# A change to a kernel

A Trainium2 kernel in raw Bass. Each change is traced through the code before it is run; then its result is given, and at the end why.

## The inputs

From the reference program:

~~~python
D_MODEL = 2048
BATCH = 1
SEQ = 256
DEPTH = 1
EPS = 1e-6
SSD_WIDTH = D_MODEL // 2
SSD_HEAD_DIM = 64
SSD_HEADS = SSD_WIDTH // SSD_HEAD_DIM
SSD_GROUPS = 2
SSD_STATE = 128
SSD_CONV = 4
SSD_CHUNK = 128
ATT_WIDTH = D_MODEL - SSD_WIDTH
ATT_HEAD_DIM = 128
ATT_HEADS = ATT_WIDTH // ATT_HEAD_DIM
ATT_KV_HEADS = 4
IDX_HEADS = 16
IDX_HEAD_DIM = 64
IDX_TOPK_MAX = 256
Q_BLOCK = 128
D_FF = 4 * D_MODEL
MIX_WIDTH = SSD_WIDTH + ATT_WIDTH
DT_COL_SCALE = 0.1
N_Z = SSD_WIDTH
N_BC = SSD_GROUPS * SSD_STATE
CONV_CH = SSD_WIDTH + 2 * N_BC
N_DT = SSD_HEADS
N_Q = ATT_HEADS * ATT_HEAD_DIM
N_KV = ATT_KV_HEADS * ATT_HEAD_DIM
N_QI = IDX_HEADS * IDX_HEAD_DIM
N_KI = IDX_HEAD_DIM
N_WI = IDX_HEADS
IN_SIZES = (N_Z, CONV_CH, N_DT, N_Q, N_KV, N_KV, N_QI, N_KI, N_WI)
IN_WIDTH = N_Z + CONV_CH + N_DT + N_Q + 2 * N_KV + N_QI + N_KI + N_WI
NSA_HEADS = 8
NSA_KV_GROUPS = 2
NSA_HPG = NSA_HEADS // NSA_KV_GROUPS
NSA_HEAD_DIM = 128
NSA_WIDTH = NSA_HEADS * NSA_HEAD_DIM
def setup_inputs(seed=0):
    out = dict(first_inputs(seed))
    for name, value in second_inputs(seed + 1).items():
        if name != "x":
            out[name + "_2"] = value
    return out
def setup_inputs(seed=0):
    import zlib
    import numpy as np
    out = dict(_drawn_inputs(seed))
    spreads = {}
    factors = {'conv_b': 6.872,
     'g_ssd': 4.369,
     'g_q': 8.0,
     'g_k': 8.0,
     'g_kidx': 4.367,
     'g_mlp': 3.142,
     'ln1_w_2': 8.0,
     'cmp_pe_k_2': 114.632,
     'cmp_pe_v_2': 145.752,
     'cmp_w1_k_2': 2.863,
     'cmp_w2_k_2': 3.009,
     'gdn_norm_w_2': 23.385,
     'ln2_w_2': 17.614,
     'ln_f_w_2': 21.956,
     'rel_table_2': 20.045}
    for name, (base, spread) in spreads.items():
        noise = np.random.default_rng([zlib.crc32(name.encode()), seed]).standard_normal(out[name].shape)
        drawn = base * np.exp(spread * noise) if base else spread * noise
        out[name] = jnp.asarray(drawn.astype(out[name].dtype))
    for name, factor in factors.items():
        out[name] = (out[name] * factor).astype(out[name].dtype)
    return out
~~~

## The kernel

This version passes the check below. Parts that the changes do not touch are left out, as marked.

~~~python
from contextlib import ExitStack
import numpy as np
import concourse.bass as bass
from concourse import mybir
F32 = mybir.dt.float32
F32R = mybir.dt.float32r
ALU = mybir.AluOpType
ACT = mybir.ActivationFunctionType
AX_X = mybir.AxisListType.X
P = 128
D = 2048
S = 256
KD = D // P
FF = 4 * D
EPS = 1e-6
NEG = -1e30
PICKED = -3e38
SSD_W, SSD_HEADS, SSD_GROUPS = 1024, 16, 2
# ... lines 19 to 21 left out
IDX_HEADS, IDX_DIM, TOPK = 16, 64, 64
Z_T, XBC_T, Q_T, K_T, QI_T = 8, 12, 8, 4, 8
NSA_HEADS, NSA_GROUPS = 8, 2
CMP_STRIDE, CMP_BLOCK, N_CMP, CMP_HID = 16, 32, 15, 256
# ... lines 26 to 29 left out
BLOCK = 512
# ... lines 31 to 34 left out
UNITS = 4
ARENA = 18128
X_AT = ARENA - KD * S
# ... lines 38 to 104 left out
MERGE_BEFORE = [("gate", 0, 3), ("gate", 0, 4), ("gate", 0, 5), ("proj", 0, 0), ("proj", 0, 1), ("proj", 0, 2),
                ("proj", 0, 3), ("proj", 0, 4), ("gate", 0, 6), ("proj", 0, 5), ("gate", 0, 7), ("proj", 0, 6),
                ("proj", 0, 7), ("gate", 1, 0), ("gate", 1, 1), ("gate", 1, 2)]
MERGE_BEHIND = [item for s in range(5) for item in (("proj", 1, s), ("gate", 1, s + 3))] + [
    ("proj", 1, s) for s in (5, 6, 7)]
# ... lines 110 to 127 stand in the diff
        out[name] = n
        n += counts[which]
# ... lines 130 to 133 left out
def rounds(n):
    for _ in range(n):
        yield
# ... lines 137 to 148 left out
def drain(*gens):
    for _ in together(*gens):
        pass
def split(ap, n):
    return ap.rearrange("p (a b) -> p a b", a=n)
def wide(ap, n):
    return ap.unsqueeze(2).to_broadcast([ap.shape[0], ap.shape[1], n])
def over(ap, n):
    return ap.unsqueeze(1).to_broadcast([ap.shape[0], n, ap.shape[1]])
def pair(buf, j):
    return buf[:, 2 * j * S:(2 * j + 2) * S]
def tile(buf, k):
    return buf[:, k * S:(k + 1) * S]
def weight_order(t):
    order, turns = [], []
    def add(name, first, n, in_turns=False):
        if in_turns:
            turns.append(len(order))
# ... lines 167 to 173 stand in the diff
                    ("w_out_att", 8), ("w_out_ssd", 8)):
        add(name, 0, n)
    mlp("w_up", "w_down")
# ... lines 177 to 216 left out
def build(nc, t_in, x_out, bias_rows, x_kept):
    with ExitStack() as ctx:
# ... lines 219 to 222 left out
        def sem(name):
            return ctx.enter_context(nc.semaphore(name))
# ... lines 225 to 231 left out
        ones = sb("ones", [P, P])
        vecs = sb("vecs", [P, sum(VECS.values())])
        eps = sb("eps", [P, 2])
        arena = sb("arena", [P, ARENA])
        psum = [ctx.enter_context(nc.psum_tensor(f"bank{i}", [P, 512], F32)) for i in range(8)]
        xT = arena[:, X_AT:ARENA]
        h_hi, h_lo, mix_hi, mix_lo = hn[:, 0, :], hn[:, 1, :], mix[:, 0, :], mix[:, 1, :]
        hn2, mix2, h2_hi, h2_lo, mix2_hi, mix2_lo = mix, hn, mix_hi, mix_lo, h_hi, h_lo
        def mat(name):
            i = MATS.index(name)
            return mats[:, i * P:(i + 1) * P]
        vec_at, at = {}, 0
# ... lines 244 to 248 left out
        def places(at, *sizes):
            out = []
            for n in sizes:
                assert at + n <= ARENA
                out.append(arena[:, at:at + n])
                at += n
            return out, at
# ... lines 256 to 269 left out
        (state_T, xdt0, xdt1, xds, b_tok, cb00, cb01, cb10, cb11, dec0, dec1, c_dec, ysq0, ysq1, gate_root), at = places(
            kept_1, 1024, 1024, 1024, 1024, 2 * P, P, P, P, P, 512, 512, 512, 512, 512, 512)
# ... lines 272 to 279 stand in the diff
        first_half_at = NSA_HEADS * S
        kv_raw = arena[:, first_half_at:first_half_at + 8 * S]
        bias3, gab3 = split(bias, NSA_HEADS), split(gab, 2)
        (w_cmp2, vsvw, sqc, sqd, root_2, conv_acc_2), shared_at = places(keep2, 4 * P, 1024, 512, 512, 512, 512)
        sq_2 = [sqc, sqd]
        blocks, _ = places(shared_at, CMP_BLOCK * 2 * N_CMP, CMP_BLOCK * 2 * N_CMP)
        (hid0, hid1, kcmpT, vcmp, pc0, pc1, cst, nst0, nst1), at = places(
            shared_at + 2 * 512 + 2 * 640, 4 * N_CMP, 4 * N_CMP, 2 * N_CMP, 2 * P, NSA_HEADS * 7, NSA_HEADS * N_CMP,
            3 * NSA_HEADS, 4, 4)
        assert at <= X_AT
        hid, p_cmp = [hid0, hid1], [pc0, pc1]
        blocks_r = [split(mix2[:, m, 8 * S:8 * S + CMP_BLOCK * 4 * N_CMP], CMP_BLOCK) for m in range(2)]
        hid_rows = [buf[0:4 * N_CMP, 0:CMP_HID] for buf in blocks]
        (np0, np1, npt0, npt1), _ = places(shared_at, 512, 512, 640, 640)
# ... lines 294 to 302 left out
        (state, conv_acc_3, d_all), at = places(0, HALF_HEADS * P, 512, 512)
        assert at <= first_half_at
        (eg,), at = places(keep2, HALF_HEADS * S)
# ... lines 306 to 314 left out
        (gdn_in1, gdn_z1), _ = places(at, 3 * HALF_HEADS * S, HALF_HEADS * S)
# ... lines 316 to 341 left out
        (x_tok0, x_tok1, ln_rows, tok_sq0, tok_sq1, tok_ss, tok_sum), _ = places(2816, D, D, D, BLOCK, BLOCK, 8, 2)
        x_tok, tok_sq = [x_tok0, x_tok1], [tok_sq0, tok_sq1]
        def block_of(c, n):
            return x_tok[c][:, BLOCK * n:BLOCK * (n + 1)]
# ... lines 346 to 352 left out
        for u, (p, _) in enumerate(unit_of):
# ... lines 354 to 360 left out
        unit_hi, unit_lo, unit_used = sem("unit_hi_made"), sem("unit_lo_made"), sem("unit_used")
        bank_read = [sem(f"gemm_bank_read{i}") for i in range(3)]
        norm_summed = sem("norm_summed")
        norm_root, norm_rstd = sem("norm_root"), sem("norm_rstd")
        norm_scaled, norm_hi, norm_lo = sem("norm_scaled"), sem("norm_hi"), sem("norm_lo")
        res_squared, res_gathered = sem("residual_squared"), sem("residual_gathered")
# ... lines 367 to 373 left out
        att_pe, att_dve, att_act = [[sem(f"att{c}_{n}") for c in range(2)] for n in ("pe", "dve", "act")]
        conv_near, conv_taps, conv_silu_done = sem("conv_near_taps"), sem("conv_far_taps"), sem("conv_silu")
        conv_halved, conv_tanh, z_tanh, gate_tanh = sem("conv_halved"), sem("conv_tanh"), sem("z_tanh"), sem("nsa_gates_tanh")
        x_back, x_saved, cmp2_loaded, grid_loaded, out_written = (
            sem("x_back"), sem("x_saved"), sem("w_cmp2_loaded"), sem("bias_grid_loaded"), sem("out_written"))
# ... lines 379 to 385 stand in the diff
        cmp_pe, cmp_dve, cmp_act = sem("compress_pe"), sem("compress_dve"), sem("compress_act")
        pc_logits, pc_exp, pc_dve = sem("compressed_logits"), sem("compressed_exp"), sem("compressed_dve")
        nsa_pe, nsa_dve, nsa_act = [[sem(f"nsa{c}_{n}") for c in range(2)] for n in ("pe", "dve", "act")]
# ... lines 389 to 391 left out
        tail_pe, tail_dve, tail_act = [[sem(f"delta_out{c}_{n}") for c in range(2)] for n in ("pe", "dve", "act")]
        delta_pe, delta_dve, delta_act = [[sem(f"delta{c}_{n}") for c in range(2)] for n in ("pe", "dve", "act")]
# ... lines 394 to 399 left out
        tok_turned, tok_copied = sem("x_turned"), sem("x_turned_copied")
        down_made, down_added = sem("down_first_tokens_made"), sem("down_added")
# ... lines 402 to 405 left out
        def bank_done(e, use):
            e.wait_ge(bank_read[use % 3], use // 3 + 1)
        block = ctx.enter_context(nc.Block())
        @block.tensor
        def _(e):
# ... lines 411 to 423 left out
            def products_moving(out, unit_at, o, n, x, at, m, first, last):
                hi, lo = w_hi[:, unit_at % UNITS, o:o + n], w_lo[:, unit_at % UNITS, o:o + n]
                e.matmul(out, x[:, 0, at:at + m], hi, start=first, stop=False)
                e.matmul(out, x[:, 0, at:at + m], lo, start=False, stop=False)
                return e.matmul(out, x[:, 1, at:at + m], hi, start=False, stop=last)
# ... lines 429 to 459 left out
            def project(tiles, x, first=0, k_tiles=KD, ready=None):
                nonlocal use
                for t in range(tiles):
                    yield from column(bank_free(), x, first, k_tiles, None if t else ready)
                    use += 1
                    yield
            def column_pair(x, ready, in_turn=1, at_four=None):
                nonlocal unit, use
                banks = []
                for _ in range(2):
                    banks.append(bank_free())
                    use += 1
                for k0 in range(0, KD, in_turn):
                    if k0 == 4 and at_four:
                        at_four()
                    for j in range(2):
                        for k in range(k0, k0 + in_turn):
                            if j == 0 and k % 2 == 0:
                                e.wait_ge(ready[0], ready[1][k])
                            n = unit + 2 * (k // UNIT_K) + j
                            if k % UNIT_K == 0:
                                e.wait_ge(unit_lo, n + 1)
                            done = products(banks[j], n, (k % UNIT_K) * P, P, x, k * S, k == 0, k == KD - 1)
                            if k % UNIT_K == UNIT_K - 1:
                                done.then_inc(unit_used, 1)
                unit += 4
            def project_tokens(width, n, x):
# ... lines 487 to 492 left out
                for k in range(KD):
                    if k % per_unit == 0:
                        e.wait_ge(unit_lo, unit + 1)
                    for c in range(2):
                        done = products_moving(banks[c][:, 0:n], unit, (k % per_unit) * width, n, x, k * S + c * P, P,
                                               k == 0, k == KD - 1)
                    if k % per_unit == per_unit - 1:
                        done.then_inc(unit_used, 1)
                        unit += 1
# ... lines 502 to 507 stand in the diff
            def gained_x(n):
                return xg_lo, [KD * n + k - k % 2 + 2 for k in range(KD)]
            def first_sums():
                yield from rounds(5)
                folded_norm(1)
# ... lines 513 to 516 left out
            drain(project(QI_T - 1, mix), first_sums())
            def head_sums():
# ... lines 519 to 522 left out
                for s in range(1, 7):
                    yield from rounds(4)
                    e.wait_ge(head_squared, s + 1)
                    e.matmul(psum[6][:, :], ones[:, :], sq_1[s % 2], start=True, stop=True).then_inc(head_summed, 1)
# ... lines 527 to 553 left out
            def turn_small(at_use, rows_n, bank):
# ... lines 555 to 559 left out
                src = dtwiT if rows_n == 33 else gabT
# ... lines 561 to 568 left out
            def attention(c):
                A = ATT
                yield from rounds(3 * c)
                for it, (qb, h0) in enumerate(att_batches[c::2]):
# ... lines 573 to 598 left out
                    for j in range(nh):
                        kv = (h0 + j) // 2
# ... lines 601 to 622 left out
                    done = e.transpose(psum[3][:, g * P:(g + 1) * P], tile(xbcT, 8 + g)[:, 0:P], mat("ident"))
# ... lines 624 to 675 left out
            def project_out_att():
                e.wait_ge(att_dve[0], 15)
                e.wait_ge(att_dve[1], 15)
                yield from project(KD, mix, 8, 8)
            drain(one_after_another(together(attention(0), attention(1)), ssd_prepare(),
                                    together(ssd_output(0), ssd_output(1)), ssd_gate()),
# ... lines 682 to 699 stand in the diff
                for half in range(2):
                    for j in range(2):
                        for c in range(2):
                            t = 4 * n + 2 * half + j
# ... lines 704 to 745 stand in the diff
            drain(project(6, mix2))
            stacked_column(hn2, normed(1))
            def compress_piece(m, n):
                nonlocal unit
# ... lines 750 to 754 left out
                for half in range(2):
                    e.wait_ge(unit_lo, unit + 1)
# ... lines 757 to 984 left out
                        e.transpose(bank_b[:, heads[j]], tile(nk_, j)[:, tok], mat("ident"))
                    for j in range(2):
                        done = e.transpose(bank_b[:, 256 + j * P:256 + (j + 1) * P], tile(nv_, j)[:, tok], mat("ident"))
# ... lines 988 to 1056 left out
        def _(e):
            unit = use = made = 0
            def split_to(n):
                nonlocal made
                while made < min(n, UNIT_AT["end"]):
                    p, half = unit_of[made]
                    i = made % UNITS
                    e.wait_ge(unit_hi, made + 1)
                    if made // 2 == UNIT_AT["gab"] // 2:
                        hi, w = split(w_hi[:, i, :], UNIT_K), ring[:, p % PIECES, half * UNIT:(half + 1) * UNIT]
                        e.tensor_tensor(hi[:, :, 64:104], split(w, UNIT_K)[:, :, 0:40], hi[:, :, 0:40].bitcast(F32),
                                        ALU.subtract).then_inc(unit_lo, 1)
                        made += 1
                        continue
                    e.tensor_tensor(w_lo[:, i, :], ring[:, p % PIECES, half * UNIT:(half + 1) * UNIT],
                                    w_hi[:, i, :].bitcast(F32), ALU.subtract).then_inc(unit_lo, 1)
                    made += 1
            def project(n_uses, per_use, evacuate=None):
                nonlocal unit, use
                for s in range(n_uses):
                    for i in range(per_use):
                        split_to(unit + UNITS)
                        unit += 1
                        if i == per_use - 1:
                            if evacuate:
                                e.wait_ge(unit_used, unit)
                                evacuate(s, psum[use % 3], bank_read[use % 3])
                            use += 1
                        yield
            def add_half(dst, bank, read):
                e.wait_ge(lifted, LIFTS[use])
                e.tensor_tensor(dst, dst, bank[:, 0:S], ALU.add).then_inc(read, 1)
# ... lines 1089 to 1092 left out
            def column_pair(dst):
                nonlocal unit, use
                split_to(unit + UNITS + 2)
                unit += 4
                for j in range(2):
                    add_half(tile(dst, j), psum[use % 3], bank_read[use % 3])
                    use += 1
# ... lines 1100 to 1367 left out
            def ssd_gate():
# ... lines 1369 to 1379 left out
                for g in range(2):
                    root = gate_root[:, g * S:(g + 1) * S]
                    e.wait_ge(gate_act, A[f"root{g}"])
                    e.reciprocal(root, root).then_inc(gate_dve, 1)
# ... lines 1384 to 1395 left out
            def project_out_att():
                e.wait_ge(x_back, 16)
                yield from project(16, 1, residual)
            drain(one_after_another(together(attention(0), attention(1)), ssd_prepare(),
# ... lines 1400 to 1452 stand in the diff
                            elif i > 5:
                                for t in range(4 * n + 2 * i - 16, 4 * n + 2 * i - 14):
                                    gained(t, "ln1", mix2)
                        if m and f == 3 and n > 0 and i == 4:
                            e.wait_ge(ln_loaded, 16)
                            e.wait_ge(tok_squared, 2 * n)
                            for c in range(2):
                                e.tensor_tensor(block_of(c, n - 1), block_of(c, n - 1),
                                                ln_rows[:, BLOCK * (n - 1):BLOCK * n], ALU.mult).then_inc(tok_gained, 1)
                    if b == 16:
                        e.wait_ge(tok_copied, 8)
                    for c in range(2):
                        if c == 0:
                            e.wait_ge(down_made, b + 1)
                        else:
                            e.wait_ge(unit_used, unit)
                        bank = psum[3 + 2 * (b % 2) + c][:, :]
                        if m == 0 and f == 0:
                            e.tensor_copy(block_of(c, n), bank).then_inc(down_added, 1)
                        else:
                            if m == 0:
# ... lines 1474 to 1488 stand in the diff
            for t in range(KD - 4, KD):
                gained(t, "ln1", mix2)
            column_pair(kv_raw)
            drain(project(6, 2, to_tiles(kv_raw[:, 2 * S:])), norm(1, "ln1", root_2[:, 0:S], h2_hi, h2_lo))
            drain(project(1, 2, to_rows(gabT, 104)))
            def compress_blocks(m):
                e.wait_ge(kv_scaled, 2 * m + 2)
                for g in range(2):
                    src = kcvc[:, (2 * m + g) * S:(2 * m + g + 1) * S].rearrange("p (m r) -> p r m", r=CMP_STRIDE)
# ... lines 1498 to 1726 left out
                    e.tensor_tensor(split(e_, 2), over(mat("ident"), 2), split(e_, 2), ALU.subtract).then_inc(delta_dve[c], 1)
# ... lines 1728 to 1831 left out
        def _(e):
            unit = use = made = 0
            def split_to(n):
                nonlocal made
                while made < min(n, UNIT_AT["end"]):
                    p, half = unit_of[made]
                    i = made % UNITS
                    if made >= 2:
                        e.wait_ge(piece_loaded[p % PIECES], 16 * (p // PIECES + 1))
                    if made >= UNITS:
                        e.wait_ge(unit_used, made - UNITS + 1)
                    e.copy(w_hi[:, i, :], ring[:, p % PIECES, half * UNIT:(half + 1) * UNIT]).then_inc(unit_hi, 1)
                    made += 1
            def lift(dst):
                e.wait_ge(unit_used, unit)
                e.copy(dst, psum[use % 3][0:dst.shape[0], S:2 * S]).then_inc(lifted, 1)
            def project(tiles, per_use, dst=None, func=None):
                nonlocal unit, use
                for t in range(tiles):
                    for i in range(per_use):
                        split_to(unit + UNITS)
                        unit += 1
                        if i == per_use - 1:
                            if dst is not None:
                                lift(tile(dst, t))
                            use += 1
                            if func and t > 0:
                                func(tile(dst, t - 1), use - 2)
                            if func and t == tiles - 1:
                                func(tile(dst, t), use - 1)
                        yield
            def column_pair(dst):
                nonlocal unit, use
                split_to(unit + UNITS + 2)
                unit += 4
                for j in range(2):
                    lift(tile(dst, j))
                    use += 1
# ... lines 1870 to 1974 left out
            def scoring():
                yield from rounds(3)
                for n in range(2 * QI_T):
# ... lines 1978 to 1981 left out
                    e.activation(split(relu_buf[n % 2], 2)[:, :, 0:nk], split(psum[3 + n % 2][:, :], 2)[:, :, 0:nk], ACT.Relu,
                                 scale=float(IDX_DIM) ** -0.5).then_inc(score_relu, 1)
# ... lines 1984 to 1996 left out
            def attention(c):
                A, V, W = ATT["act"], ATT["dve"], ATT["pe"]
                pr, pt, st = relu_buf[c], (pt0, pt1)[c], (st0, st1)[c]
                for it, (qb, h0) in enumerate(att_batches[c::2]):
# ... lines 2001 to 2007 left out
                    for j in range(nh):
                        done = e.activation(pr[:, j * nk:(j + 1) * nk], pr[:, j * nk:(j + 1) * nk], ACT.Exp,
                                            bias=st[:, j:j + 1], scale=1.0, accum_out=st[:, 4 + j:5 + j])
# ... lines 2011 to 2076 left out
            def ssd_gate():
                A, V = GATE["act"], GATE["dve"]
                for g in range(2):
                    for j in range(2):
                        e.wait_ge(gate_dve, V[f"zy{g}{j}"])
                        e.activation(ysq[g][j], pair(zT, 2 * g + j), ACT.Square).then_inc(gate_act, 1)
                    yield
                yield
                for g in range(2):
                    e.wait_ge(gate_pe, g + 1)
                    e.activation(gate_root[:, g * S:(g + 1) * S], psum[6 + g][:, 0:S], ACT.Sqrt, bias=eps[:, 0:1],
                                 scale=1.0 / (SSD_W // SSD_GROUPS)).then_inc(gate_act, 1)
                    for j in range(2):
                        e.wait_ge(gate_dve, V[f"g{g}{j}"])
                        e.copy(pair(mix_hi, 2 * g + j), pair(zT, 2 * g + j)).then_inc(gate_act, 1)
                    yield
            e.wait_ge(rows_written, 16)
            drain(one_after_another(together(attention(0), attention(1)), ssd_prepare(),
# ... lines 2095 to 2134 stand in the diff
                    e.activation(tok_sq[c], block_of(c, n), ACT.Square,
                                 accum_out=tok_ss[:, 4 * c + n:4 * c + n + 1]).then_inc(tok_squared, 1)
            def gained_pair(s):
                e.wait_ge(back_added, s + 1)
# ... lines 2139 to 2165 stand in the diff
                gained_pair(s)
            n_gathered += 1
            column_pair(kv_raw)
            drain(project(6, 2, kv_raw[:, 2 * S:]), norm(1, "ln1", root_2[:, 0:S], h2_hi))
            drain(project(1, 2, gabT))
            def gate_tanhs():
                e.wait_ge(small_copied, 3)
                e.activation(split(gates, 2), gab3[:, :, 0:24], ACT.Tanh, scale=0.5).then_inc(gate_tanh, 1)
                e.activation(split(beta, 2), gab3[:, :, 32:40], ACT.Tanh, scale=0.5).then_inc(gate_tanh, 1)
            def blocks_hi(m):
                e.wait_ge(blk_added, m + 1)
                e.copy(blocks_r[m][:, :, 0:2 * N_CMP], split(blocks[m], CMP_BLOCK)).then_inc(blk_hi, 1)
            def compress_rows(m):
                e.wait_ge(unit_used, unit)
                e.copy(hid_rows[m], psum[3][0:4 * N_CMP, 0:CMP_HID]).then_inc(cmp_act, 1)
            def compress_gelu(m):
                e.wait_ge(cmp_pe, 2 * m + CMP["pe"]["turned"])
                e.activation(hid[m], psum[4][:, 0:4 * N_CMP], ACT.Gelu_apprx_tanh).then_inc(cmp_act, 1)
# ... lines 2184 to 2424 left out
            for c in range(2):
                e.wait_ge(tok_summed, c + 1)
                e.activation(tok_sum[:, c:c + 1], tok_sum[:, c:c + 1], ACT.Sqrt, bias=eps[:, 0:1],
                             scale=1.0 / D).then_inc(tok_root, 1)
# ... lines 2429 to 2438 left out
        def _(e):
# ... lines 2440 to 2456 left out
            def near_taps(stage, dst, name, tiles, accs, t_buf, first, with_bias=None):
                nonlocal n_conv
                for i in range(12):
                    t, src, a, tmp = first + i, tile(dst, i), accs[i % 3], tile(t_buf, i % 2)
# ... lines 2461 to 2487 left out
            e.dma_start(xT, t_in["x"]).then_inc(x_back, 16)
# ... lines 2489 to 2491 left out
            e.dma_start(x_kept, xT).then_inc(x_saved, 16)
            e.wait_ge(x_saved, 16)
            normed(1, root_2[:, 0:S])
            for t in range(8):
                bank_done(e, USE["kv"] + t)
                e.wait_ge(norm_lo, 8 + 4 + t // 2 + 1)
                e.tensor_tensor(arena[:, X_AT + (8 + t) * S:X_AT + (9 + t) * S], tile(kv_raw, t), root_2[:, 0:S],
                                ALU.mult).then_inc(kv_scaled, 1)
            e.wait_ge(up_lo, 32)
            e.wait_ge(rows_written, 16)
            e.dma_start(bias3, grid).then_inc(grid_loaded, 16)
            e.dma_start(w_cmp2, t_in["w_cmp2"]).then_inc(cmp2_loaded, 16)
            near_taps("gdn0", gdn_in0, "conv_w2", 24, conv_accs[1], sqc, 0)
            near_taps("gdn1", gdn_in1, "conv_w2", 24, conv_accs[2], arena[:, 1536:2048], 12)
# ... lines 2506 to 2512 left out
            e.dma_start(xT, x_kept).then_inc(x_back, 16)
# ... lines 2514 to 2517 left out
        def _(e):
            def load_x(n):
                part = slice(n * KD * S // 4, (n + 1) * KD * S // 4)
                e.dma_start(xT[:, part], t_in["x"][:, part]).then_inc(x_loaded[n], 16)
# ... lines 2522 to 2541 left out
def columns(w, k_tiles=KD):
    n = w.shape[1] // P
    return np.ascontiguousarray(w.reshape(k_tiles, P, n, P).transpose(2, 1, 0, 3)).reshape(n, P, -1)
def halves(w):
    return np.ascontiguousarray(columns(w, 8).reshape(-1, 2, P, UNIT).transpose(0, 2, 1, 3)).reshape(-1, P, PIECE)
def pieces(w, width):
    return np.ascontiguousarray(w.reshape(KD, P, width).transpose(1, 0, 2).reshape(P, -1, PIECE).transpose(1, 0, 2))
# ... lines 2549 to 2556 left out
def kernel(**inputs):
# ... lines 2558 to 2563 left out
    at, cut = 0, {}
    for name, n in (("z", 1024), ("xbc", 1536), ("dt", 16), ("q", 1024), ("k", 512), ("v", 512), ("qi", 1024),
                    ("ki", 64), ("wi", 16)):
        cut[name] = w_in[:, at:at + n]
        at += n
    at = 0
    for name, n in (("nq", 1024), ("kv", 1536), ("gate", 24), ("qkv", 3072), ("gz", 1024), ("a", 8), ("b", 8),
                    ("merge", 4096)):
        cut[name] = w_in2[:, at:at + n]
        at += n
    kv = [cut["kv"][:, 256 * i:256 * i + 256] for i in range(6)]
# ... lines 2575 to 2577 left out
    conv2 = _np.concatenate([conv2[:, 1024 * m + 512 * h:1024 * m + 512 * h + 512] for h in range(2)
                             for m in range(3)], axis=1)
    cmp1 = [row_tiles(a[n][0], CMP_BLOCK).reshape(P, -1, PIECE).transpose(1, 0, 2) for n in ("cmp_w1_k_2", "cmp_w1_v_2")]
    papb = [halves(a[n][0]) for n in ("w_pa_2", "w_pb_2")]
# ... lines 2582 to 2587 stand in the diff
        g_k=channels(a["g_k"][0]), g_ki=channels(_np.concatenate([a["g_kidx"][0], a["g_kidx"][0]])),
        conv_w=channels(a["conv_w"][0]), conv_b=channels(a["conv_b"][0]),
        d_skip=channels(_np.repeat(a["d_skip"][0], 64)), dt_bias=everywhere(a["dt_bias"][0]),
# ... lines 2591 to 2594 left out
    arrays = {
# ... lines 2596 to 2602 left out
        "w_cmp2": _np.concatenate([row_tiles(a["cmp_w2_k_2"][0], 2), row_tiles(a["cmp_w2_v_2"][0], 2)], axis=1),
        "w_qi": columns(cut["qi"]),
        "w_q": columns(cut["q"]),
        "w_k": columns(cut["k"]),
        "w_v": pieces(cut["v"], 512),
        "w_xbc": columns(cut["xbc"]),
# ... lines 2609 to 2615 stand in the diff
        "w_vsvw": pieces(_np.concatenate([kv[3], kv[5]], axis=1), 512),
        "w_cmp1": _np.concatenate(cmp1),
        "w_gdn0": columns(half[0]),
        "w_gdn1": columns(half[1]),
        "w_gz0": columns(cut["gz"][:, 0:512]),
        "w_gz1": columns(cut["gz"][:, 512:1024]),
# ... lines 2622 to 2628 stand in the diff
    nc = _bacc.Bacc("TRN2", target_bir_lowering=False, num_devices=1)
    t_in, feed = {}, {}
    for name, v in arrays.items():
        v = _np.ascontiguousarray(v)
# ... lines 2633 to 2641 left out
~~~

## The check

Each version is built for the chip and then run in the instruction-level simulator with its race detector on. The run must end, and the outputs must be finite and agree with the reference within bounds. A version can fail by a data race, a semaphore race, a deadlock, NaN or inf, wrong values, a read of memory that it has not written, or a refusal by the build. The simulator fills memory that was never written with NaN and refuses most reads of bytes that still belong to an earlier tile. The race detector takes semaphore waits and drains, with what follows from them, as order. Queue order serves between TensorE's matmuls and transposes, except in the row-tile case below; on another engine it does not order a compute instruction's write after an earlier compute instruction's read, whatever the distance. It also counts as data races, when nothing orders them, two engines on one PSUM bank and 32-partition quadrant, reads included; two matmuls from different row tiles of one tiling mode into one bank and quadrant; and two Pool instructions in which different Q7 cores both read or both write the same 16 partitions, the cores being counted from each operand's start partition. A wait on an engine's compute instruction covers its earlier compute instructions. Most reads of SBUF or PSUM bytes last written under another tensor's name are refused, padding included.

## Change 1, to the kernel above

~~~diff
--- before.py
+++ after.py
@@ -110,18 +110,17 @@
 def merge_size(items):
     return 2 * len(items), sum(4 if kind == "gate" else 2 for kind, _, _ in items)
 STAGES = dict(qi=(8, 16), kidt=(1, 2), q=(8, 16), k=(4, 8), v=(2, 8), xbc=(12, 24), z=(8, 16),
-              out_att=(16, 16), out_ssd=(16, 16), mlp=(64, 256), kv=(8, 16), gab=(1, 2), nq_vsvw=(10, 40),
+              out_att=(16, 16), out_ssd=(16, 16), mlp=(0, 256), kv=(8, 16), gab=(1, 2), nq_vsvw=(10, 40),
               gdn0=(12, 24), gz0=(4, 8), merge_early=merge_size(MERGE_EARLY), gdn1=(12, 24), gz1=(4, 8),
               merge_before=merge_size(MERGE_BEFORE), merge_behind=merge_size(MERGE_BEHIND), w_o=(16, 32),
-              mlp2=(64, 256))
+              mlp2=(0, 256))
 NORM_TURNS = (17, 17)
 FOLDED = 8
 WARM_UP = 14
 LIFTED = dict(qi=range(8), kidt=range(1), q=range(8), k=range(4), xbc=range(12), z=range(8),
-              mlp=range(64), kv=range(8), gab=range(1), nq_vsvw=range(8), gdn0=range(12),
+              kv=range(8), gab=range(1), nq_vsvw=range(8), gdn0=range(12),
               gz0=range(4), merge_early=range(2 * len(MERGE_EARLY)), gdn1=range(12), gz1=range(4),
-              merge_before=range(2 * len(MERGE_BEFORE)), merge_behind=range(2 * len(MERGE_BEHIND)),
-              mlp2=range(64))
+              merge_before=range(2 * len(MERGE_BEFORE)), merge_behind=range(2 * len(MERGE_BEHIND)))
 def starts(which):
     out, n = {}, 0
     for name, counts in STAGES.items():
@@ -167,7 +166,7 @@
         order.extend(t[name][first + i] for i in range(n))
     def mlp(up, down):
         for f in range(FF // D):
-            add(up, f * KD, KD, f == 0)
+            add(up, f * KD, KD)
             add(down, f * KD, KD)
     add("w_qi", 0, QI_T, True)
     for name, n in (("w_kidt", 1), ("w_q", Q_T), ("w_k", K_T), ("w_v", 4), ("w_xbc", XBC_T), ("w_z", Z_T),
@@ -272,8 +271,9 @@
         assert at <= X_AT - (XBC_T + Z_T) * S
         xdt, cbT, dec, ysq = [xdt0, xdt1], [[cb00, cb01], [cb10, cb11]], [dec0, dec1], [[ysq0, ysq1], [dec0, dec1]]
         att_batches = [(0, 0), (0, 4), (1, 0), (1, 2), (1, 4), (1, 6)]
-        (sqa, sqb, root_m, relu_a, relu_b, relu_c), at = places(0, 512, 512, S, 512, 512, 512)
-        sq_m, relu_m = [sqa, sqb], [relu_a, relu_b, relu_c]
+        (relu0_, relu1_, root_m), _ = places(0, 2 * BLOCK, 2 * BLOCK, 2)
+        (up_turned0, up_turned1), _ = places(10240, 4 * S, 4 * S)
+        relu_m, turned_m = [relu0_, relu1_], [up_turned0, up_turned1]
         sq_total, *sq_bufs = [arena[:, X_AT - 512 * n:X_AT - 512 * (n - 1)] for n in (1, 2, 3)]
         (bias, gdn_in0, gdn_z0, gab, gates, beta), keep2 = places(
             0, NSA_HEADS * S, 3 * HALF_HEADS * S, HALF_HEADS * S, 80, 48, 16)
@@ -379,7 +379,8 @@
         prep_pe, prep_dve, prep_act = sem("ssd_prep_pe"), sem("ssd_prep_dve"), sem("ssd_prep_act")
         out_pe, out_dve, out_act = [[sem(f"ssd_out{c}_{n}") for c in range(2)] for n in ("pe", "dve", "act")]
         gate_pe, gate_dve, gate_act = sem("ssd_gate_pe"), sem("ssd_gate_dve"), sem("ssd_gate_act")
-        up_scaled, up_squared, up_hi, up_lo = sem("up_scaled"), sem("up_squared"), sem("up_hi"), sem("up_lo")
+        up_made, up_read, up_squared, up_turned, up_hi, up_lo = (
+            sem("up_first_tokens_made"), sem("up_read"), sem("up_squared"), sem("up_turned"), sem("up_hi"), sem("up_lo"))
         xg_hi, xg_lo = sem("gained_x_hi"), sem("gained_x_lo")
         gate_sigmoid, pads_cleared = sem("nsa_gates"), sem("pads_cleared")
         blk_added, blk_hi, blk_lo = sem("blocks_added"), sem("blocks_hi"), sem("blocks_lo")
@@ -502,6 +503,11 @@
                         yield
             def normed(i):
                 return norm_lo, [8 * i + k // 2 + 1 for k in range(KD)]
+            def token_norm(i):
+                e.wait_ge(res_gathered, FOLDED * i)
+                for c in range(2):
+                    done = e.matmul(psum[7][:, c:c + 1], sq_total[:, c * P:(c + 1) * P], ones[:, 0:1], start=True, stop=True)
+                done.then_inc(norm_summed, 1)
             def folded_norm(i):
                 e.wait_ge(res_gathered, FOLDED * i)
                 e.matmul(psum[7][:, 0:S], ones[:, :], sq_total[:, 0:S], start=True, stop=True).then_inc(norm_summed, 1)
@@ -682,18 +688,17 @@
                   one_after_another(project(XBC_T + Z_T, hn), project_out_att()))
             A = GATE["dve"]
             drain(project(KD, mix, 0, 8, (gate_dve, [A[f"lo{k // 4}{k // 2 % 2}"] for k in range(8)])))
-            def turned_x():
-                for b in range(8):
-                    n, c = b // 2, b % 2
-                    yield from rounds(2)
-                    for t in range(4 * n + 1, 4 * n + 4):
+            def turned_x(b):
+                n, c = b // 2, b % 2
+                if b == 0:
+                    for t in range(KD):
                         bank_done(e, USE["w_o"] + t)
-                    if b >= 4:
-                        e.wait_ge(tok_copied, b - 3)
-                    for j in range(4):
-                        done = e.transpose(psum[3 + b % 4][:, j * P:(j + 1) * P],
-                                           tile(xT, 4 * n + j)[:, c * P:(c + 1) * P], mat("ident"))
-                    done.then_inc(tok_turned, 1)
+                if b >= 3:
+                    e.wait_ge(tok_copied, b - 2)
+                for j in range(4):
+                    done = e.transpose(psum[b % 3][:, j * P:(j + 1) * P],
+                                       tile(xT, 4 * n + j)[:, c * P:(c + 1) * P], mat("ident"))
+                done.then_inc(tok_turned, 1)
             def turned_back(n):
                 b = 3 * (D // BLOCK) + n
                 e.wait_ge(down_added, 2 * (b + 1))
@@ -704,42 +709,62 @@
                             done = e.transpose(psum[3 + 2 * (b % 2) + half][:, j * S + c * P:j * S + (c + 1) * P],
                                                x_tok[c][:, t * P:(t + 1) * P], mat("ident"))
                     done.then_inc(back_turned, 1)
+            def up_blocks(m, f, x):
+                nonlocal unit
+                for n in range(D // BLOCK):
+                    b = (4 * m + f) * (D // BLOCK) + n
+                    for k in range(KD):
+                        if m and f == 0 and n == 1 and k % 2 == 0:
+                            turned_x(k // 2)
+                        if f == 0 and n == 0:
+                            if k % 2 == 0:
+                                e.wait_ge(xg_lo, gained_x(1 + 2 * m)[1][k])
+                            if k == 12:
+                                token_norm(2 + 2 * m)
+                        if k % 2 == 0:
+                            e.wait_ge(unit_lo, unit + 1)
+                        for c in range(2):
+                            if k == 0 and n >= 2:
+                                e.wait_ge(up_read, 2 * (b - 2) + c + 1)
+                            elif k == 0 and f > 0:
+                                e.wait_ge(down_added, 2 * (b - 2) + c + 1)
+                            done = products_moving(psum[3 + 2 * (n % 2) + c][:, :], unit, (k % 2) * BLOCK, BLOCK, x,
+                                                   k * S + c * P, P, k == 0, k == KD - 1)
+                            if c == 0 and k == KD - 1:
+                                done.then_inc(up_made, 1)
+                        if k % 2:
+                            done.then_inc(unit_used, 1)
+                            unit += 1
             def down_blocks(m, f, hid):
                 nonlocal unit
                 for n in range(D // BLOCK):
                     b = (4 * m + f) * (D // BLOCK) + n
-                    if m and b < 18:
-                        e.wait_ge(tok_copied, 8)
-                    elif b >= 2:
-                        e.wait_ge(down_added, 2 * (b - 1))
                     back = m == 0 and f == 3
                     if back and n >= 2:
                         e.wait_ge(back_added, 2 * (n - 1))
                     for k in range(KD):
                         if back and n > 0 and k == 8:
                             turned_back(n - 1)
-                        if n == 0 and k % 2 == 0:
-                            e.wait_ge(up_lo, 8 * (4 * m + f) + k // 2 + 1)
+                        if n == 0 and k % 4 == 0:
+                            e.wait_ge(up_lo, b + k // 4 + 1)
                         if k % 2 == 0:
                             e.wait_ge(unit_lo, unit + 1)
                         for c in range(2):
-                            done = products_moving(psum[3 + 2 * (b % 2) + c][:, :], unit, (k % 2) * BLOCK, BLOCK, hid,
+                            if k == 0 and n >= 2:
+                                e.wait_ge(down_added, 2 * (b - 2) + c + 1)
+                            elif k == 0:
+                                e.wait_ge(up_read, 2 * (b + 2) + c + 1)
+                            done = products_moving(psum[3 + 2 * (n % 2) + c][:, :], unit, (k % 2) * BLOCK, BLOCK, hid,
                                                    k * S + c * P, P, k == 0, k == KD - 1)
                             if c == 0 and k == KD - 1:
                                 done.then_inc(down_made, 1)
                         if k % 2:
                             done.then_inc(unit_used, 1)
                             unit += 1
-            def mlp(n, x, hid):
-                ready = gained_x(1 + 2 * n)
+            def mlp(m, x, hid):
                 for f in range(FF // D):
-                    if f == 0:
-                        column_pair(x, ready)
-                        folded_norm(2 + 2 * n)
-                        drain(project(KD - 2, x), *([turned_x()] if n else []))
-                    else:
-                        drain(project(KD, x))
-                    down_blocks(n, f, hid)
+                    up_blocks(m, f, x)
+                    down_blocks(m, f, hid)
             mlp(0, hn, mix)
             column_pair(mix2, gained_x(2), at_four=lambda: turned_back(3))
             folded_norm(3)
@@ -1400,53 +1425,56 @@
                                     together(ssd_output(0), ssd_output(1)), ssd_gate()),
                   one_after_another(conv_stage(0, xbcT, zT, Z_T, "conv_w", XBC_T, 0), project_out_att()))
             drain(project(16, 1, gained_residual("g_mlp", hn)))
-            n_up = 0
-            def relu_scaled(t):
-                nonlocal n_up, use
-                buf = relu_m[n_up % 3]
-                add_half(tile(buf, t % 2), psum[use % 3], bank_read[use % 3])
-                if t % 2:
-                    bank_done(e, use - 1)
-                    bank_done(e, use)
-                    if n_up % 32 == 0:
-                        split_to(unit + UNITS)
-                        e.wait_ge(norm_root, 2 + 2 * (n_up // 32))
-                        e.reciprocal(root_m, root_m).then_inc(norm_rstd, 1)
-                        e.wait_ge(norm_rstd, 2 + 2 * (n_up // 32))
-                    e.scalar_tensor_tensor(out=split(buf, 2), in0=split(buf, 2), scalar=0.0, in1=over(root_m, 2), op0=ALU.max,
-                                           op1=ALU.mult).then_inc(up_scaled, 1)
-                    n_up += 1
-                use += 1
-            def squared_lo(n, hid):
-                e.wait_ge(up_hi, n + 1)
-                e.tensor_tensor(pair(hid[:, 1, :], n % 8), relu_m[n % 3], pair(hid[:, 0, :], n % 8).bitcast(F32),
+            def turn_up(b, i):
+                buf, out = relu_m[b % 2], turned_m[b % 2]
+                if i == 1:
+                    e.wait_ge(up_squared, 2 * (b + 1))
+                if i in (1, 2):
+                    for q in (2 * i - 2, 2 * i - 1):
+                        for r in range(4):
+                            src = buf[32 * r:32 * r + 32, :].rearrange("p (c t w) -> p c t w", c=2, t=4)
+                            dst = out[32 * q:32 * q + 32, :].rearrange("p (t c w) -> p c t w", t=4, c=2)
+                            done = e.transpose(dst[:, :, :, 32 * r:32 * r + 32], src[:, :, :, 32 * q:32 * q + 32])
+                    done.then_inc(up_turned, 1)
+            def squared_lo(b, hid):
+                e.wait_ge(up_turned, 2 * (b + 1))
+                e.wait_ge(up_hi, b + 1)
+                at = b % 4 * 4 * S
+                e.tensor_tensor(hid[:, 1, at:at + 4 * S], turned_m[b % 2], hid[:, 0, at:at + 4 * S].bitcast(F32),
                                 ALU.subtract).then_inc(up_lo, 1)
-            def up_tiles(first, hid):
+            def up_blocks(m, f, hid):
                 nonlocal unit
-                for t in range(first, KD):
-                    for i in range(2):
+                for n in range(D // BLOCK):
+                    b = (4 * m + f) * (D // BLOCK) + n
+                    for i in range(8):
                         split_to(unit + UNITS)
                         unit += 1
-                        if i == 1:
-                            relu_scaled(t)
-                            if t % 2 == 0 and t > 0:
-                                squared_lo(n_up - 1, hid)
-                            elif t == KD - 1:
-                                squared_lo(n_up - 1, hid)
-                        yield
+                        if f == 0 and n == 0 and i == 7:
+                            e.wait_ge(norm_root, 2 + 2 * m)
+                            e.reciprocal(root_m, root_m).then_inc(norm_rstd, 1)
+                        if n > 0:
+                            if i in (1, 2):
+                                turn_up(b - 1, i)
+                            elif i == 4:
+                                squared_lo(b - 1, hid)
             def back_to_x(n):
                 b = 3 * (D // BLOCK) + n
                 for half in range(2):
                     e.wait_ge(back_turned, 2 * n + half + 1)
                     e.tensor_tensor(pair(xT, 2 * n + half), pair(xT, 2 * n + half), psum[3 + 2 * (b % 2) + half][:, :],
                                     ALU.add).then_inc(back_added, 1)
-            def down_blocks(m, f):
+            def down_blocks(m, f, hid):
                 nonlocal unit
                 for n in range(D // BLOCK):
                     b = (4 * m + f) * (D // BLOCK) + n
                     for i in range(8):
                         split_to(unit + UNITS)
                         unit += 1
+                        if n == 0:
+                            if i in (1, 2):
+                                turn_up(b + 3, i)
+                            elif i == 4:
+                                squared_lo(b + 3, hid)
                         if m == 0 and f == 3 and n > 0:
                             if i == 5:
                                 back_to_x(n - 1)
@@ -1474,15 +1502,9 @@
                                 e.wait_ge(down_added, 2 * (b - 4) + c + 1)
                             e.tensor_tensor(block_of(c, n), block_of(c, n), bank, ALU.add).then_inc(down_added, 1)
             def mlp(m, hid):
-                nonlocal unit
                 for f in range(FF // D):
-                    if f == 0:
-                        split_to(unit + UNITS + 2)
-                        unit += 4
-                        relu_scaled(0)
-                        relu_scaled(1)
-                    drain(up_tiles(0 if f else 2, hid))
-                    down_blocks(m, f)
+                    up_blocks(m, f, hid)
+                    down_blocks(m, f, hid)
             mlp(0, mix)
             split_to(unit + UNITS)
             back_to_x(D // BLOCK - 1)
@@ -2095,40 +2117,47 @@
                                     together(ssd_output(0), ssd_output(1)), ssd_gate()),
                   one_after_another(conv_stage(0, xbcT, zT, Z_T), project(16, 1)))
             drain(project_gathered(1, "g_mlp", hn))
-            n_up = 0
-            def up_tile(t, hid):
-                nonlocal n_up, use
-                buf = relu_m[n_up % 3]
-                if n_up >= 3:
-                    e.wait_ge(up_lo, n_up - 2)
-                lift(tile(buf, t % 2))
-                use += 1
-                if t % 2:
-                    if n_up % 32 == 0:
-                        split_to(unit + UNITS)
-                        e.wait_ge(norm_summed, 2 + 2 * (n_up // 32))
-                        e.activation(root_m, psum[7][:, 0:S], ACT.Sqrt, bias=eps[:, 0:1], scale=1.0 / D).then_inc(norm_root, 1)
-                    e.wait_ge(up_scaled, n_up + 1)
-                    e.activation(buf, buf, ACT.Square).then_inc(up_squared, 1)
-                    e.wait_ge(up_squared, n_up + 1)
-                    e.copy(pair(hid[:, 0, :], n_up % 8), buf).then_inc(up_hi, 1)
-                    n_up += 1
-            def up_tiles(first, hid):
+            def relu_squared(b):
+                buf = relu_m[b % 2]
+                if b >= 2:
+                    e.wait_ge(up_turned, 2 * (b - 1))
+                for c in range(2):
+                    if c == 0:
+                        e.wait_ge(up_made, b + 1)
+                    else:
+                        e.wait_ge(unit_used, unit)
+                    e.activation(buf[:, c * BLOCK:(c + 1) * BLOCK], psum[3 + 2 * (b % 2) + c][:, :], ACT.Relu,
+                                 scale=root_m[:, c:c + 1]).then_inc(up_read, 1)
+                for c in range(2):
+                    part = buf[:, c * BLOCK:(c + 1) * BLOCK]
+                    e.wait_ge(up_read, 2 * b + c + 1)
+                    e.activation(part, part, ACT.Square).then_inc(up_squared, 1)
+            def squared_hi(b, hid):
+                at = b % 4 * 4 * S
+                e.wait_ge(up_turned, 2 * (b + 1))
+                e.copy(hid[:, 0, at:at + 4 * S], turned_m[b % 2]).then_inc(up_hi, 1)
+            def turned_copy(b):
+                e.wait_ge(tok_turned, b + 1)
+                e.copy(block_of(b % 2, b // 2), psum[b % 3][:, :]).then_inc(tok_copied, 1)
+            def up_blocks(m, f, hid):
                 nonlocal unit
-                for t in range(first, KD):
-                    for i in range(2):
+                for n in range(D // BLOCK):
+                    b = (4 * m + f) * (D // BLOCK) + n
+                    for i in range(8):
+                        if n > 0 and i == 0:
+                            if f == 0 and n == 1:
+                                e.wait_ge(norm_rstd, 2 + 2 * m)
+                            relu_squared(b - 1)
                         split_to(unit + UNITS)
                         unit += 1
-                        if i == 1:
-                            up_tile(t, hid)
-                        yield
-            def turned_copies():
-                yield
-                for b in range(8):
-                    n, c = b // 2, b % 2
-                    yield from rounds(2)
-                    e.wait_ge(tok_turned, b + 1)
-                    e.copy(block_of(c, n), psum[3 + b % 4][:, :]).then_inc(tok_copied, 1)
+                        if f == 0 and n == 0 and i == 7:
+                            e.wait_ge(norm_summed, 2 + 2 * m)
+                            e.activation(root_m, psum[7][:, 0:2], ACT.Sqrt, bias=eps[:, 0:1],
+                                         scale=1.0 / D).then_inc(norm_root, 1)
+                        if n > 0 and i == 3:
+                            squared_hi(b - 1, hid)
+                        if m and f == 0 and 8 * n + i in range(9, 17):
+                            turned_copy(8 * n + i - 9)
             def squares(n):
                 for c in range(2):
                     e.wait_ge(down_added, 2 * (2 * (FF // D) - 1) * (D // BLOCK) + 2 * n + c + 1)
@@ -2139,27 +2168,26 @@
                 for t in (2 * s, 2 * s + 1):
                     e.activation(tile(mix2[:, 0, :], t), tile(xT, t), ACT.Copy, scale=vec("ln1", t)).then_inc(xg_hi, 1)
                 gather(s)
-            def down_blocks(m, f):
+            def down_blocks(m, f, hid):
                 nonlocal unit
                 for n in range(D // BLOCK):
+                    b = (4 * m + f) * (D // BLOCK) + 3
                     for i in range(8):
+                        if n == 0 and i == 0:
+                            relu_squared(b)
                         split_to(unit + UNITS)
                         unit += 1
+                        if n == 0 and i == 3:
+                            squared_hi(b, hid)
                         if f == FF // D - 1 and n > 0:
                             if m and i == 1:
                                 squares(n - 1)
                             elif m == 0 and i > 5:
                                 gained_pair(2 * n + i - 8)
             def mlp(m, hid):
-                nonlocal unit
                 for f in range(FF // D):
-                    if f == 0:
-                        split_to(unit + UNITS + 2)
-                        unit += 4
-                        up_tile(0, hid)
-                        up_tile(1, hid)
-                    drain(up_tiles(0 if f else 2, hid), *([turned_copies()] if f == 0 and m else []))
-                    down_blocks(m, f)
+                    up_blocks(m, f, hid)
+                    down_blocks(m, f, hid)
             mlp(0, mix)
             split_to(unit + UNITS)
             for s in (6, 7):
@@ -2582,6 +2610,8 @@
     def down_tokens(w):
         return _np.concatenate([pieces(w[D * f:D * (f + 1), BLOCK * n:BLOCK * (n + 1)], BLOCK)
                                 for f in range(FF // D) for n in range(D // BLOCK)])
+    def up_tokens(w):
+        return _np.concatenate([pieces(w[:, BLOCK * n:BLOCK * (n + 1)], BLOCK) for n in range(FF // BLOCK)])
     mats, hot = constants()
     vec_parts = dict(
         g_mix=channels(a["g_mix"][0]), g_ssd=channels(a["g_ssd"][0]), g_q=channels(a["g_q"][0]),
@@ -2609,7 +2639,7 @@
         "w_z": columns(cut["z"]),
         "w_out_ssd": halves(a["w_out"][0][0:1024]),
         "w_out_att": halves(a["w_out"][0][1024:2048]),
-        "w_up": columns(a["w_up"][0]),
+        "w_up": up_tokens(a["w_up"][0]),
         "w_down": down_tokens(a["w_down"][0]),
         "w_kv": columns(_np.concatenate([kv[0], kv[1], kv[2], kv[4]], axis=1)),
         "w_nq": columns(cut["nq"]),
@@ -2622,7 +2652,7 @@
         "w_merge": columns(cut["merge"]),
         "w_papb": _np.concatenate(papb),
         "w_o": columns(a["w_o_2"][0]),
-        "w_up2": columns(a["w_up_2"][0]),
+        "w_up2": up_tokens(a["w_up_2"][0]),
         "w_down2": down_tokens(a["w_down_2"][0]),
         "ln_f_rows": everywhere(a["ln_f_w_2"]),
     }
~~~

### Trace

1. The hunks in order.
- STAGES and LIFTED: `mlp` and `mlp2` go from 64 uses to 0, still 256 units, and lose their lifts.
- weight_order: `mlp` drops its paired turns for `up`.
- Arena: relu_m becomes two 1024-wide buffers at 0 and 1024, root_m two columns at 2048, turned_m two 1024-wide buffers from 10240.
- Semaphores: up_scaled goes; up_made, up_read and up_turned come.
- TensorE: token_norm is new; turned_x moves to banks 0 to 2; up_blocks writes banks 3 to 6; down_blocks waits on new counts.
- VectorE: relu_scaled and up_tiles are replaced by turn_up, squared_lo and up_blocks.
- ScalarE: relu_squared, squared_hi and turned_copy are new.
- Host: `w_up` and `w_up2` are packed by up_tokens.

2. Do the unit counts agree? Each up or down block consumes 8 units (16 k tiles, two per unit). One f takes 4 up and 4 down blocks, 64 units, and four f give 256. Both split loops advance 8 per block as well. up_tokens cuts the 8192 columns into 16 blocks in the order f, n, and `add(up, f * KD, KD)` takes 16 pieces for four blocks if a block gives 4 pieces, the same as down_tokens. The unit numbering agrees with 256.

3. Do the arena places collide? relu_m fills 0 to 2047 and root_m 2048 to 2049. x_tok starts at 2816 and takes two D, to 6911; ln_rows ends at 8959; tok_sq ends at 9983; tok_ss and tok_sum end at 9993. turned_m is 10240 to 12287. X_AT is 18128 - 4096 = 14032, so the sq buffers occupy 12496 to 14031. Nothing overlaps among these. Whether the DMA of ln_rows waits rightly is in left-out lines.

4. Are banks 3 to 6 ordered? First trip, m=0, f=0: n=0 and 1 write banks 3 to 6 without a wait; the earlier users end before the gained x on which `e.wait_ge(xg_lo, ...)` waits, as far as printed lines show. For n=2, b=2, the wait is `up_read >= c + 1`, which is the read of block 0 half c. Down n=0, b=0 waits up_read >= 5 + c, block 2's half c, bank 3 + c. Down n=2 waits down_added >= c + 1. At f=1, n=0, b=4, the wait is down_added >= 5 + c, down block 2's half c. Each is the bank's last user.

5. Does the norm chain run? token_norm issues at k=12 of the first block, before unit 6. ScalarE at i=7 waits norm_summed 2 and writes root_m; VectorE waits norm_root 2 and takes the reciprocal; relu_squared(0) follows `e.wait_ge(norm_rstd, 2 + 2 * m)`. The matmul gives sums per token in columns 0 and 1, which the `scale=root_m[:, c:c + 1]` operand needs. Relu of a positively scaled value equals the scaled relu. This chain is sound.

6. Can turned_x stall? turned_x(3) waits tok_copied 1. turned_copy(0) comes at ScalarE index 9 (n=1, i=1), after a split that needs n=1's unit 0 used; TensorE is by then at unit 1 or later. turned_x(7) waits tok_copied 5, whose copy(4) comes at i=5 and needs only unit 4 used. No cycle arises here.

7. What does turn_up move? src has the view `"p (c t w) -> p c t w"`, sliced to [32, 2, 4, 32]. dst has `"p (t c w) -> p c t w"`, sliced to [32, 2, 4, 32]. If the eight 32x32 blocks are streamed in stored order, block 1 is read from c=0, t=1 and written to t=0, c=1. The hidden tile t=0 at its second 128 tokens then receives features of tile 1 for the first tokens. That would be wrong values.

8. What becomes of up_lo's count? Before, squared_lo ran once per pair of tiles: 8 per f, 32 in mlp(0). Now squared_lo(b) runs once per block: up_blocks calls it for blocks 0, 1, 2 of an f and down_blocks for block 3. That is 4 per f, 16 in mlp(0), 32 only after both MLPs. TensorE's wait was rescaled: `e.wait_ge(up_lo, b + k // 4 + 1)` tops out at 12 + 4 = 16 for m=0, f=3.

9. Are other waits on up_lo left? The Pool queue still holds `e.wait_ge(up_lo, 32)`, outside every hunk. It stands after the kv_scaled writes and before `e.dma_start(bias3, grid)`, `e.dma_start(w_cmp2, ...)`, near_taps for gdn0 and gdn1, and `e.dma_start(xT, x_kept)`. After mlp(0) the value is 16, so Pool stops there.

10. Can the second MLP lift it to 32 regardless? Its squared_lo calls come at the end of the VectorE program, after compression, NSA and the delta stages. Those stages need the compression weights, the bias grid and the near taps, all issued behind Pool's wait. Their consumer waits (cmp2_loaded, grid_loaded) are mostly in left-out lines, but the data comes from no other printed place. The second MLP's gained x also rests on the residual in xT, which Pool reloads only after the wait. The loop closes: Pool waits for MLP 2, and MLP 2 waits for Pool.

11. Do other removed names leave waits? up_scaled has no printed reader after the change. squared_hi and turn_up agree on `2 * (b + 1)`. relu_squared(b) waits up_turned 2(b - 1), the two increments of block b - 2. squared_lo reads turned_m and then turn_up(b + 2) overwrites it after up_squared; ScalarE's copy of block b precedes that in its queue and a wait on an engine's compute instruction covers its earlier compute instructions. TensorE's up_lo wait and later chain order the VectorE read.

12. Weighing. The stale threshold of step 9 is certain on every schedule and stops the run halfway, before outputs can be compared. The block order of step 7 could spoil values, but would be seen only in a run that ends. The forecast is a hang, with Pool waiting for 32 on a semaphore at 16.

Verdict before the run: it deadlocks (chance of passing: 2 in 100).

### Result

The version deadlocked.

~~~text
DeadlockException: Deadlock detected!
simulate(): machine quiescent with 26 timeline(s) still parked — deadlock:
  core 0 I-16948: parked on SemWait { wait: SyncWait { sync_type: semaphore, id: 113, ant_name: Some("unit_hi_made"), wait_mode: sem_ge_imm, wait_value: Some(420), wait_reg: None }, receive_overhead_ns: 7 }
  core 0 I-21629: parked on SemWait { wait: SyncWait { sync_type: semaphore, id: 188, ant_name: Some("compress_pe"), wait_mode: sem_ge_imm, wait_value: Some(2), wait_reg: None }, receive_overhead_ns: 8 }
  core 0 I-24214: parked on SemWait { wait: SyncWait { sync_type: semaphore, id: 180, ant_name: Some("up_lo"), wait_mode: sem_ge_imm, wait_value: Some(32), wait_reg: None }, receive_overhead_ns: 8 }
[cut]
~~~

## Trying a fix

Steps 8 and 9 found this fault. The line `up_lo`, wait value 32, parked as I-24214, is Pool's unchanged wait. Likely consequences are the lines `compress_pe` at 2 and `unit_hi_made` at 420; the list is cut. The threshold must become 16, one count per block of the first MLP.

~~~diff
--- before.py
+++ after.py
@@ -2526,5 +2526,5 @@
                 e.tensor_tensor(arena[:, X_AT + (8 + t) * S:X_AT + (9 + t) * S], tile(kv_raw, t), root_2[:, 0:S],
                                 ALU.mult).then_inc(kv_scaled, 1)
-            e.wait_ge(up_lo, 32)
+            e.wait_ge(up_lo, 16)
             e.wait_ge(rows_written, 16)
             e.dma_start(bias3, grid).then_inc(grid_loaded, 16)
~~~

The first MLP raises up_lo to exactly 16, and its last increment follows the last reads of relu_m in turn_up, so Pool may then overwrite that space and load the second block's data. The remaining risk is step 7: the blocks are stored in c, t order at the source and t, c order at the destination. The build accepted it, but if the blocks are matched in stored order, wrong values appear next. Chance of passing: 50 in 100.

The patched version passed the check.

The run confirms that 16 is a threshold Pool reaches, and that outputs agree and no race is reported in the simulator; the patched version was not run on a chip. The patch cures the fault and gives up nothing of the change. The transpose lines stayed as they were and the values came out right, so the risk that the forecast took from step 7 is refuted.

## Why change 1 failed

The rule comes from the code: a `wait_ge` passes only when increments reach its value. Before the change `squared_lo` ran once per pair of tiles, 8 times per `f`, so the first MLP's 4 × 8 increments met Pool's threshold exactly. The last of them came from the split of its last hidden values, before its last down blocks ended. A chip would hang too: the program itself cannot reach the old threshold (not run).

The trace in hindsight. The verdict of a deadlock was right. Steps 8 and 9 decided it.

Step 7 is false in its conclusion: the patched version keeps the transpose lines and its outputs agree with the reference, so no block moves wrongly. Step 12 carries that error on.

Step 11 is false in "TensorE's up_lo wait": for block 0 that wait comes only in `down_blocks`, after `turn_up(2)` is due. The later `unit_lo` increments, the TensorE block and `up_squared` give the order.

Step 10 partly rested on left-out consumer waits; the result settles that the loop closes. The pass of the patched version settles steps 3 and 4 in the simulator.

To carry over. When a change alters how often a semaphore is incremented per stage, recount every wait on that name on all engines, including those outside the diff, such as a Pool wait for the stage's last increment.
